# Deeper buffering of the output-projection weight staging and of the final combine-and-normalise phase

A Trainium2 kernel in raw Bass, reviewed for correctness before it was run.

## The reference

~~~python
import jax, jax.numpy as jnp
from jax import lax
import numpy as np
D_MODEL = 1024
BATCH = 1
SEQ = 2048
DEPTH = 1
CHUNK = 64
HEAD_DIM = 64
SB_WIDTH = D_MODEL // 2
N_SB_HEADS = SB_WIDTH // HEAD_DIM
POOL_WINDOWS = (2, 4, 8, 16)
N_POOL_GROUPS = len(POOL_WINDOWS)
POOL_WIDTH = D_MODEL // 2
POOL_GROUP_DIM = POOL_WIDTH // N_POOL_GROUPS
N_BRANCHES = 2
MIX_PROJ_WIDTH = 3 * SB_WIDTH + POOL_WIDTH + N_BRANCHES * D_MODEL
Q_BLOCK = 128
N_EXPERT_GROUPS = 4
EXPERTS_PER_GROUP = 8
N_EXPERTS = N_EXPERT_GROUPS * EXPERTS_PER_GROUP
TOP_K_INNER = 2
D_EXPERT = D_MODEL // 2
MOE_BLOCK = 256
N_MOD = 6
EPS = 1e-6
kernel_name = 'hybrid_stickbreak_pool_hmoe_block'
def rms_norm(x, g):
    xf = x.astype(jnp.float32)
    y = xf * lax.rsqrt(jnp.mean(xf * xf, axis=-1, keepdims=True) + EPS)
    return (y * g.astype(jnp.float32)).astype(x.dtype)
def modulate(h, shift, scale):
    return h * (1.0 + scale[:, None, :]) + shift[:, None, :]
def stick_breaking_attention(q, k, v):
    seq = q.shape[2]
    inv_sqrt_d = HEAD_DIM ** -0.5
    outs = []
    for blk in range(seq // Q_BLOCK):
        q0 = blk * Q_BLOCK
        kv = q0 + Q_BLOCK
        z = jnp.einsum('bhtd,bhsd->bhts', q[:, :, q0:kv], k[:, :, :kv]).astype(jnp.float32) * inv_sqrt_d
        t_pos = q0 + jnp.arange(Q_BLOCK)[:, None]
        s_pos = jnp.arange(kv)[None, :]
        past = s_pos < t_pos
        log_stay = jnp.where(past, jax.nn.log_sigmoid(-z), 0.0)
        log_between = lax.cumsum(log_stay, axis=3, reverse=True) - log_stay
        a = jnp.where(past, jnp.exp(jax.nn.log_sigmoid(z) + log_between), 0.0)
        outs.append(jnp.einsum('bhts,bhsd->bhtd', a.astype(v.dtype), v[:, :, :kv]))
    return jnp.concatenate(outs, axis=2)
def multiscale_pool(p):
    b, s, _ = p.shape
    pg = p.reshape(b, s, N_POOL_GROUPS, POOL_GROUP_DIM).astype(jnp.float32)
    cs = jnp.concatenate([jnp.zeros((b, 1, N_POOL_GROUPS, POOL_GROUP_DIM), jnp.float32),
                          jnp.cumsum(pg, axis=1)], axis=1)
    t = jnp.arange(s)
    outs = []
    for g, w in enumerate(POOL_WINDOWS):
        lo = jnp.maximum(t + 1 - w, 0)
        win_sum = cs[:, 1:, g] - cs[:, lo, g]
        count = (t + 1 - lo).astype(jnp.float32)
        outs.append(win_sum / count[None, :, None])
    pooled = jnp.stack(outs, axis=2)
    return (pooled - pg).astype(p.dtype)
def hybrid_mixer(h, w_in, pool_w, pool_scale, w_branch_sb, w_branch_pool, w_out):
    b, s, _ = h.shape
    proj = h @ w_in
    q, k, v, p, gate_sb, gate_pool = jnp.split(
        proj, [SB_WIDTH, 2 * SB_WIDTH, 3 * SB_WIDTH, 3 * SB_WIDTH + POOL_WIDTH,
               3 * SB_WIDTH + POOL_WIDTH + D_MODEL], axis=-1)
    def heads(a):
        return a.reshape(b, s, N_SB_HEADS, HEAD_DIM).transpose(0, 2, 1, 3)
    o_sb = stick_breaking_attention(heads(q), heads(k), heads(v))
    o_sb = o_sb.transpose(0, 2, 1, 3).reshape(b, s, SB_WIDTH)
    pooled = multiscale_pool(p).reshape(b, s, N_POOL_GROUPS, POOL_GROUP_DIM)
    o_pool = jnp.einsum('bsgc,gcd->bsgd', pooled, pool_w).reshape(b, s, POOL_WIDTH) * pool_scale
    merged = (jax.nn.sigmoid(gate_sb) * (o_sb @ w_branch_sb)
              + jax.nn.sigmoid(gate_pool) * (o_pool @ w_branch_pool))
    return merged @ w_out
def hierarchical_moe(h, w_rg, b_rg, w_re, b_re, w_gate, w_up, w_down):
    b, s, d = h.shape
    n = b * s
    t = h.reshape(n, d)
    rows = jnp.arange(n)
    grp_logits = (t @ w_rg).astype(jnp.float32) + b_rg.astype(jnp.float32)
    grp_prob = jax.nn.softmax(grp_logits, axis=-1)
    _, gsel = lax.top_k(grp_logits, 1)
    p_group = grp_prob[rows, gsel[:, 0]]
    exp_logits = jnp.einsum('nd,gde->nge', t, w_re).astype(jnp.float32) + b_re.astype(jnp.float32)
    in_group = exp_logits[rows, gsel[:, 0]]
    top_val, top_idx = lax.top_k(in_group, TOP_K_INNER)
    combine = p_group[:, None] * jax.nn.softmax(top_val, axis=-1)
    expert_id = gsel * EXPERTS_PER_GROUP + top_idx
    nk = n * TOP_K_INNER
    flat_e = expert_id.reshape(nk)
    flat_tok = jnp.repeat(rows, TOP_K_INNER)
    flat_w = combine.reshape(nk)
    order = jnp.argsort(flat_e)
    sorted_e = flat_e[order]
    counts = jnp.zeros((N_EXPERTS,), jnp.int32).at[flat_e].add(1)
    padded = ((counts + MOE_BLOCK - 1) // MOE_BLOCK) * MOE_BLOCK
    pad_end = jnp.cumsum(padded)
    pad_start = pad_end - padded
    start = jnp.cumsum(counts) - counts
    dest = pad_start[sorted_e] + (jnp.arange(nk) - start[sorted_e])
    n_slots = ((nk + MOE_BLOCK - 1) // MOE_BLOCK + N_EXPERTS) * MOE_BLOCK
    n_blocks = n_slots // MOE_BLOCK
    slot_tok = jnp.zeros((n_slots,), jnp.int32).at[dest].set(flat_tok[order])
    slot_w = jnp.zeros((n_slots,), flat_w.dtype).at[dest].set(flat_w[order])
    block_e = jnp.minimum(jnp.searchsorted(pad_end, jnp.arange(n_blocks) * MOE_BLOCK, side='right'),
                          N_EXPERTS - 1)
    xs = t[slot_tok].reshape(n_blocks, MOE_BLOCK, d)
    def expert_block(args):
        xb, e = args
        return (jax.nn.silu(xb @ w_gate[e]) * (xb @ w_up[e])) @ w_down[e]
    ys = lax.map(expert_block, (xs, block_e)).reshape(n_slots, d)
    out = jnp.zeros((n, d), t.dtype).at[slot_tok].add(ys * slot_w[:, None].astype(t.dtype))
    return out.reshape(b, s, d)
def setup_inputs(seed: int = 0) -> dict:
    key = jax.random.key(seed)
    ks = jax.random.split(key, 20)
    f32 = jnp.float32
    def nrm(k, shape, scale):
        return jax.random.normal(k, shape, f32) * scale
    L = DEPTH
    return {
        'x': nrm(ks[0], (BATCH, SEQ, D_MODEL), 1.0),
        'c': nrm(ks[1], (BATCH, D_MODEL), 1.0),
        'norm1_g': 1.0 + nrm(ks[2], (L, D_MODEL), 0.05),
        'norm2_g': 1.0 + nrm(ks[3], (L, D_MODEL), 0.05),
        'w_ada': nrm(ks[4], (L, D_MODEL, N_MOD * D_MODEL), 0.5 * D_MODEL ** -0.5),
        'b_ada': nrm(ks[5], (L, N_MOD * D_MODEL), 0.01),
        'w_in': nrm(ks[6], (L, D_MODEL, MIX_PROJ_WIDTH), D_MODEL ** -0.5),
        'pool_w': nrm(ks[7], (L, N_POOL_GROUPS, POOL_GROUP_DIM, POOL_GROUP_DIM), POOL_GROUP_DIM ** -0.5),
        'pool_scale': 1.0 + nrm(ks[8], (L, POOL_WIDTH), 0.1),
        'w_branch_sb': nrm(ks[9], (L, SB_WIDTH, D_MODEL), SB_WIDTH ** -0.5),
        'w_branch_pool': nrm(ks[10], (L, POOL_WIDTH, D_MODEL), POOL_WIDTH ** -0.5),
        'w_out': nrm(ks[11], (L, D_MODEL, D_MODEL), D_MODEL ** -0.5),
        'w_route_group': nrm(ks[12], (L, D_MODEL, N_EXPERT_GROUPS), D_MODEL ** -0.5),
        'b_route_group': nrm(ks[13], (L, N_EXPERT_GROUPS), 0.01),
        'w_route_expert': nrm(ks[14], (L, N_EXPERT_GROUPS, D_MODEL, EXPERTS_PER_GROUP), D_MODEL ** -0.5),
        'b_route_expert': nrm(ks[15], (L, N_EXPERT_GROUPS, EXPERTS_PER_GROUP), 0.01),
        'w_exp_gate': nrm(ks[16], (L, N_EXPERTS, D_MODEL, D_EXPERT), D_MODEL ** -0.5),
        'w_exp_up': nrm(ks[17], (L, N_EXPERTS, D_MODEL, D_EXPERT), D_MODEL ** -0.5),
        'w_exp_down': nrm(ks[18], (L, N_EXPERTS, D_EXPERT, D_MODEL), D_EXPERT ** -0.5),
        'norm_f_g': 1.0 + nrm(ks[19], (D_MODEL,), 0.05),
    }
def reference(x, c, norm1_g, norm2_g, w_ada, b_ada, w_in, pool_w, pool_scale,
              w_branch_sb, w_branch_pool, w_out, w_route_group, b_route_group,
              w_route_expert, b_route_expert, w_exp_gate, w_exp_up, w_exp_down, norm_f_g):
    c_act = jax.nn.silu(c)
    for layer in range(DEPTH):
        mods = c_act @ w_ada[layer] + b_ada[layer]
        shift1, scale1, gate1, shift2, scale2, gate2 = jnp.split(mods, N_MOD, axis=-1)
        h = modulate(rms_norm(x, norm1_g[layer]), shift1, scale1)
        x = x + gate1[:, None, :] * hybrid_mixer(
            h, w_in[layer], pool_w[layer], pool_scale[layer],
            w_branch_sb[layer], w_branch_pool[layer], w_out[layer])
        h = modulate(rms_norm(x, norm2_g[layer]), shift2, scale2)
        x = x + gate2[:, None, :] * hierarchical_moe(
            h, w_route_group[layer], b_route_group[layer], w_route_expert[layer],
            b_route_expert[layer], w_exp_gate[layer], w_exp_up[layer], w_exp_down[layer])
    return rms_norm(x, norm_f_g)
_drawn_inputs = setup_inputs
def setup_inputs(seed=0):
    import zlib
    import numpy as np
    out = dict(_drawn_inputs(seed))
    spreads = {}
    factors = {'norm1_g': 4.256,
     'norm2_g': 3.151,
     'b_ada': 4.518,
     'pool_scale': 3.355,
     'b_route_group': 8.0,
     'b_route_expert': 8.0}
    for name, (base, spread) in spreads.items():
        noise = np.random.default_rng([zlib.crc32(name.encode()), seed]).standard_normal(out[name].shape)
        drawn = base * np.exp(spread * noise) if base else spread * noise
        out[name] = __import__('jax').numpy.asarray(drawn.astype(out[name].dtype))
    for name, factor in factors.items():
        out[name] = (out[name] * factor).astype(out[name].dtype)
    return out
~~~

## The kernel before

This version passed the check below.

Parts that the change does not touch are left out, as marked.

~~~python
from contextlib import ExitStack
import concourse.bass as bass
from concourse import mybir
ALU = mybir.AluOpType
ACT = mybir.ActivationFunctionType
AX_X = mybir.AxisListType.X
F32 = mybir.dt.float32
I32 = mybir.dt.int32
U32 = mybir.dt.uint32
F32R = mybir.dt.float32r
ds = bass.ds
P = 128
SEQ, D = 2048, 1024
KD = D // P
TILES = SEQ // P
BANK = 512
HD = 64
SBW = D // 2
PAIRS = SBW // P
POOLW = D // 2
GROUPS = 4
WINDOWS = (2, 4, 8, 16)
PAD = 16
EPS = 1e-6
EG, EPG = 4, 8
NE = EG * EPG
F = D // 2
KF = F // P
BLOCKS = 2 * SEQ // P + NE
K_OFF, V_OFF, P_OFF, GS_OFF, GP_OFF = SBW, 2 * SBW, 3 * SBW, 3 * SBW + POOLW, 3 * SBW + POOLW + D
class Scope:
# ... lines 32 to 34 left out
    def sb(self, name, shape, dt=F32):
        return self.stack.enter_context(self.nc.sbuf_tensor(f"{self.tag}_{name}", shape, dt))
    def ps(self, name, shape, dt=F32):
        return self.stack.enter_context(self.nc.psum_tensor(f"{self.tag}_{name}", shape, dt))
    def sem(self, name):
        handle = self.stack.enter_context(self.nc.semaphore(f"{self.tag}_{name}"))
        self.numbers.append(handle.num)
        return handle
    def sems(self, name, n):
        return [self.sem(f"{name}{k}") for k in range(n)]
def clear_phase(nc):
# ... lines 46 to 79 left out
def modulation_phase(nc, ins, const, mod1, c_act):
    N = 2 * D // BANK
    WIDE = KD // 2
    with ExitStack() as stack:
# ... lines 84 to 97 left out
        def _(sp):
            for n in range(N):
                sp.dma_start(w[:, n], w_ada[:, :, n * BANK:(n + 1) * BANK]).then_inc(w_loaded[n], 16)
            sp.dma_start(mod1[:], ins["b_ada"][0:1, 0:2 * D].partition_broadcast(P)).then_inc(b_loaded, 16)
            sp.dma_start(g[:], ins["norm1_g"][0:1].partition_broadcast(P)).then_inc(g_loaded, 16)
# ... lines 103 to 108 left out
        def _(pe):
            pe.wait_ge(wide_done, WIDE)
            for n in range(N):
                pe.wait_ge(w_loaded[n], 16)
                for k in range(WIDE):
                    pe.matmul(out[:, n], c_wide[:, k], w[:, n, k], start=(k == 0), stop=False)
# ... lines 115 to 117 left out
        def _(dve):
# ... lines 119 to 129 left out
            for n in range(N):
                dve.wait_ge(w_loaded[n], 16)
                for k in range(WIDE, KD):
                    if k == WIDE:
# ... lines 134 to 145 left out
def front_phase(nc, ins, const, mod1, mod2, gate2, hT, opT_dram):
    CHUNKS, TC = SEQ // BANK, BANK // P
    RING = 4
    L = BANK + PAD
    with ExitStack() as stack:
        s = Scope(nc, stack, "fr")
        PARTS = ("high", "low")
# ... lines 153 to 197 left out
        def _(sp):
            def load_x(n):
                if n >= 2:
                    sp.wait_ge(scaled, n - 1)
                t = TILES - 1 - n
                sp.dma_start(x[:, n % 2], ins["x"][0, t * P:(t + 1) * P, :]).then_inc(x_loaded[n % 2], 16)
                if n < GROUPS:
                    if n >= 2:
                        sp.wait_ge(w_low, n - 1)
                    sp.dma_start(raw[:, n % 2], w_in[:, :, P_OFF + n * P:P_OFF + (n + 1) * P]).then_inc(raw_loaded[n % 2], 16)
                if n == GROUPS:
# ... lines 209 to 225 left out
        def _(pe):
# ... lines 227 to 233 left out
            def project(i, q):
                if i == 0 and q == 0:
                    pe.wait_ge(w_low, GROUPS)
                if i and q == 0:
                    pe.wait_ge(pT_done, i * (GROUPS + 1) - 1)
# ... lines 239 to 259 left out
        def _(act):
            def square(n):
                act.wait_ge(x_loaded[n % 2], 16 * (n // 2 + 1))
                if n >= 2:
                    act.wait_ge(rstd_done, n - 1)
# ... lines 265 to 268 left out
            def norm(n):
                if n + 1 < TILES:
                    square(n + 1)
                if n < GROUPS:
                    act.wait_ge(raw_loaded[n % 2], 16 * (n // 2 + 1))
                    act.copy(w[0][:, n], raw[:, n % 2]).then_inc(w_high, 1)
                t = TILES - 1 - n
                act.wait_ge(turn_done, n + 1)
                act.copy(hT[:, :, t * P:(t + 1) * P], turned[:].rearrange("p (k t) -> p k t", k=KD)).then_inc(hT_done, 1)
            def project(i, q):
                act.wait_ge(hT_done, (i + 1) * TC)
                for k in (2 * q, 2 * q + 1):
                    n = i * KD + k
                    if n >= RING:
                        act.wait_ge(piece_used, n - RING + 1)
                    act.copy(piece[0][:, n % RING], hT[:, k, tokens(i)]).then_inc(piece_high, 1)
            def take(i):
                act.wait_ge(piece_used, (i + 1) * KD)
                if i >= 2:
                    act.wait_ge(mean_done, (i - 1) * GROUPS)
                for g in range(GROUPS):
                    act.copy(pT[:, i % 2, g, 0:BANK], proj[:, g]).then_inc(pT_done, 1)
                if i:
                    act.wait_ge(pT_done, i * (GROUPS + 1) - 1)
                    act.copy(pT[:, i % 2, :, BANK:L], pT[:, 1 - i % 2, :, 0:PAD]).then_inc(pT_done, 1)
            def finish(i, g):
                n = i * GROUPS + g
# ... lines 296 to 312 left out
        def _(dve):
            done = 0
            def chained(ins_):
# ... lines 316 to 318 left out
                dve.wait_ge(sums_done, done)
            def low(out, source, high, sem):
                dve.tensor_tensor(out, source, high.bitcast(F32), ALU.subtract).then_inc(sem, 1)
            def norm(n):
# ... lines 323 to 331 left out
            def norm_ahead(n):
                if n + 1 < TILES:
                    norm(n + 1)
                if n < GROUPS:
                    dve.wait_ge(w_high, n + 1)
                    low(w[1][:, n], raw[:, n % 2], w[0][:, n], w_low)
            def project(i, q):
# ... lines 339 to 370 left out
def attention_phase(nc, ins, const, hT, o_dram, c_act, mod2, gate2, w_loaded):
    CHUNK = BANK // P
    CHUNKS = SEQ // BANK
    RING = 3
# ... lines 375 to 378 left out
    N = len(steps)
    PIECES = CHUNKS * KD
    last_step = {q: n for n, (q, _, _, _, last) in enumerate(steps) if last}
    PIECES_AT = (24, 27, 30)
    with ExitStack() as stack:
        s = Scope(nc, stack, "att")
        PARTS = ("high", "low")
# ... lines 386 to 419 left out
        def _(pool):
            STEPS, COLS2, COLS = 5, 3 * D // PAIRS, D // PAIRS
            PIECES_ADA = (COLS2 + COLS) // P
            def ada_sums(g):
                for u in range(PIECES_ADA):
                    in_mod2, v = u < COLS2 // P, u - COLS2 // P
                    at, part = ((g * COLS2 + (2 * D + u * P), mod2[:, ds(g * COLS2 + u * P, P)]) if in_mod2 else
                                (g * COLS + (5 * D + v * P), gate2[:, ds(g * COLS + v * P, P)]))
                    pool.dma_start(raw[:], w_ada[:, :, ds(at, P)]).then_inc(w_loaded, 16)
                    pool.wait_ge(w_loaded, g * (16 * (3 + PIECES_ADA)) + 16 * (u + 1))
                    done = u * STEPS
                    def step(out, a, b, op=ALU.add):
# ... lines 432 to 438 left out
                    step(part, part, raw[:, 0])
            pool.wait_ge(w_low, 3)
            ada_sums(0)
            with pool.Fori(1, PAIRS) as g:
                for j, off in enumerate((0, K_OFF, V_OFF)):
                    pool.wait_ge(w_low, g * 3 + j)
                    pool.dma_start(raw[:], w_in[:, :, ds(g * P + off, P)]).then_inc(w_loaded, 16)
                    pool.wait_ge(w_loaded, g * (16 * (3 + PIECES_ADA)) + (16 * (j + 1) - 48))
                    pool.wait_ge(piece_used, g * PIECES + RING)
                    pool.nop(nofuse=True)
                    pool.tensor_copy(w[0][:, j], raw[:]).then_inc(w_high, 1)
                    pool.wait_ge(w_high, g * 3 + (j + 1))
                    pool.tensor_tensor(w[1][:, j], raw[:], w[0][:, j].bitcast(F32), ALU.subtract).then_inc(w_low, 1)
                pool.wait_ge(w_low, g * 3 + 3)
                ada_sums(g)
        @block.tensor
        def _(pe):
            pe.sem_inc(piece_used, RING)
            pe.wait_ge(v_pad, 1)
            with pe.Fori(0, PAIRS) as g:
                pe.wait_ge(w_low, g * 3 + 3)
                def turn_dv(c):
                    pe.wait_ge(dvT_done, g * CHUNKS + (c + 1))
# ... lines 462 to 537 left out
        def _(act):
            def split_piece(g, n):
                act.wait_ge(piece_used, g * PIECES + (n + 1))
                act.copy(piece[0][:, n % RING], columns(n)).then_inc(piece_high, 1)
            def take(g, c):
                tokens = slice(c * BANK, (c + 1) * BANK)
                act.wait_ge(piece_used, g * PIECES + (RING + KD * (c + 1)))
                q_bank, k_bank, v_bank = banks[c % 2]
                for h in range(2):
                    act.copy(q_sides[h][side(h), tokens], q_bank[side(h)]).then_inc(high_done, 1)
                for h in range(2):
                    act.copy(k_twice[h][side(h), tokens], k_bank[side(h)]).then_inc(high_done, 1)
                for h in range(2):
                    act.copy(k_twice[h][side(h, other=True), tokens], k_bank[side(h)]).then_inc(high_done, 1)
                act.copy(vT[:, tokens], v_bank).then_inc(high_done, 1)
                if c >= 2:
                    copy_dv(g, c - 2)
            def copy_dv(g, c):
                act.wait_ge(dv_turned, g * CHUNKS + (c + 1))
                act.copy(dv[:, c * CHUNK:(c + 1) * CHUNK].rearrange("p t n -> p (t n)"), acc[:, c % 2]).then_inc(dv_done, 1)
            for j, off in enumerate((0, K_OFF, V_OFF)):
                act.dma_start(raw0[j], w_in[:, :, off:off + P]).then_inc(w0_loaded[j], 16)
            for j in range(3):
                act.wait_ge(w0_loaded[j], 16)
                act.copy(w[0][:, j], raw0[j]).then_inc(w_high, 1)
            for n in range(RING):
                split_piece(0, n)
            with act.Fori(0, PAIRS) as g:
# ... lines 566 to 577 left out
                for n in range(N):
# ... lines 579 to 584 left out
                    for h in range(2):
                        act.wait_ge(turn_done, at(g, n, h))
                        if n >= 2:
                            act.wait_ge(pv_done, at(g, n - 2, h))
                        act.copy(prodT[n % 2][h][:, 0:m * P], turned[:, h, 0:m * P]).then_inc(prodT_done, 1)
        @block.vector
        def _(dve):
            def low(out, source, high):
                return dve.tensor_tensor(out, source, high.bitcast(F32), ALU.subtract)
            def split_piece(g, n):
                dve.wait_ge(piece_high, g * PIECES + (n + 1))
                low(piece[1][:, n % RING], columns(n), piece[0][:, n % RING]).then_inc(piece_low, 1)
            def take(g, c):
                tokens = slice(c * BANK, (c + 1) * BANK)
                q_bank, k_bank, _ = banks[c % 2]
                dve.wait_ge(high_done, g * (7 * CHUNKS) + (7 * c + 2))
                for h in range(2):
                    low(q_sides[h][side(h, other=True), tokens], q_bank[side(h)], q_sides[h][side(h), tokens]).then_inc(low_done, 1)
                dve.wait_ge(high_done, g * (7 * CHUNKS) + (7 * c + 6))
                for h in range(2):
                    low(k_low[side(h), tokens], k_bank[side(h)], k_twice[h][side(h), tokens]).then_inc(low_done, 1)
                if c >= 1:
                    step_v(g, c - 1)
# ... lines 608 to 616 left out
            for j in range(3):
                dve.wait_ge(w_high, j + 1)
                low(w[1][:, j], raw0[j], w[0][:, j]).then_inc(w_low, 1)
            for n in range(RING):
                split_piece(0, n)
# ... lines 622 to 661 left out
def branches_phase(nc, ins, const, hT, o_dram, opT_dram, mT_dram):
    NB, TB, KS = SEQ // BANK, BANK // P, SBW // P
    UNITS = 2 * KD
    with ExitStack() as stack:
        s = Scope(nc, stack, "mix")
        PARTS = ("high", "low")
# ... lines 668 to 688 left out
        def _(sp):
            with sp.Fori(0, NB) as b:
                with sp.Fori(0, KD) as d:
                    for j, (off, wbr) in enumerate(((GS_OFF, w_sb), (GP_OFF, w_pl))):
                        sp.wait_ge(w_low, b * UNITS + 2 * d + (j + 1))
                        sp.dma_start(raw_g[:, j], w_in[:, :, ds(d * P + off, P)]).then_inc(w_loaded[j], 16)
                        sp.dma_start(raw_b[:, j], wbr[:, :, ds(d * P, P)]).then_inc(w_loaded[j], 16)
        @block.gpsimd
        def _(pool):
# ... lines 698 to 705 left out
        def _(pe):
# ... lines 707 to 714 left out
            def gate_product(b, d, j, first=False):
                n = b * UNITS + 2 * d + j
                pe.wait_ge(w_low, n + 3)
                pe.wait_ge(gate_done, n + 1)
                before = (lambda k: pe.wait_ge(hT_low, b * KD + (k + 1))) if first and j == 0 else None
# ... lines 720 to 774 left out
        def _(act):
            def split(n, j, i):
                act.wait_ge(w_loaded[j], i * 32 + 32)
                act.wait_ge(branch_mm, n + 1)
                act.copy(wg[j][0][:], raw_g[:, j]).then_inc(w_high, 1)
                act.copy(wb[j][0][:], raw_b[:, j]).then_inc(w_high, 1)
            def split_hT(b):
                act.wait_ge(gate_mm, b * UNITS + 1)
                for k in range(KD):
                    act.copy(hTb[0][:, k], columns(b, k)).then_inc(hT_high, 1)
            def start(b):
                act.wait_ge(branch_mm, b * UNITS + 2)
                for t in range(TB):
                    act.wait_ge(turn_done, b * TB + (TB + t + 1))
                    act.copy(oT[0][:, :, t * P:(t + 1) * P], turned[:, t].rearrange("p (k t) -> p k t", k=KS)).then_inc(oT_high, 1)
                for k in range(KS):
                    act.wait_ge(op_loaded[k % 2], b * (8 * KS) + 16 * (k // 2 + 1))
                    act.copy(opT[0][:, k], op[:, k % 2]).then_inc(opT_high, 1)
            def unit(b, d, j):
                n = b * UNITS + 2 * d + j
# ... lines 795 to 806 left out
        def _(dve):
            def low(out, source, high, done):
                dve.tensor_tensor(out, source, high.bitcast(F32), ALU.subtract).then_inc(done, 1)
            def split(n, j, i):
                dve.wait_ge(w_high, 2 * n + 1)
                dve.tensor_tensor(wg[j][1][:], raw_g[:, j], wg[j][0][:].bitcast(F32), ALU.subtract).then_inc(wg_low, 1)
                dve.wait_ge(w_high, 2 * n + 2)
                dve.wait_ge(wg_low, n + 1)
                dve.tensor_tensor(wb[j][1][:], raw_b[:, j], wb[j][0][:].bitcast(F32), ALU.subtract).then_inc(w_low, 1)
            def split_hT(b):
                for k in range(KD):
                    dve.wait_ge(hT_high, b * KD + (k + 1))
                    low(hTb[1][:, k], columns(b, k), hTb[0][:, k], hT_low)
            def start(b):
                for t in range(TB):
                    dve.wait_ge(oT_high, b * TB + (t + 1))
                    low(oT[1][:, :, t * P:(t + 1) * P], turned[:, t].rearrange("p (k t) -> p k t", k=KS),
                        oT[0][:, :, t * P:(t + 1) * P], oT_low)
                for k in range(KS):
                    dve.wait_ge(opT_high, b * KS + (k + 1))
                    low(opT[1][:, k], op[:, k % 2], opT[0][:, k], opT_low)
            def unit(b, d, j):
                n = b * UNITS + 2 * d + j
                dve.wait_ge(gate_done, n + 3)
                dve.wait_ge(branch_mm, n + 3)
                dve.tensor_tensor(gate[:, j], gate[:, j], branch_ps[:, j], ALU.mult).then_inc(part_done, 1)
                if j == 1:
                    dve.wait_ge(part_done, n + 3)
                    dve.wait_ge(stored, b * (16 * KD) + d * 16 + 16)
                    dve.tensor_tensor(mT[:], gate[:, 0], gate[:, 1], ALU.add).then_inc(mT_done, 1)
            dve.sem_inc(w_low, 2)
            dve.sem_inc(opT_low, 2)
            dve.sem_inc(part_done, 2)
            dve.sem_inc(mT_done, 1)
            all_units(dve, split_hT, start, unit, split, lambda b, d: None, True)
def output_phase(nc, ins, const, mod2, gate2, logits, mT_dram, x2_dram, h2_dram):
    with ExitStack() as stack:
        s = Scope(nc, stack, "out")
        PARTS = ("high", "low")
        raw_w = s.sb("raw_w", [P, 2, D])
        w = [s.sb(f"w_{part}", [P, KD, D], F32R) for part in PARTS]
        raw_m = s.sb("raw_m", [P, 2, KD, P])
        mT = [[s.sb(f"mT{u}_{part}", [P, KD, P], F32R) for part in PARTS] for u in range(2)]
        x, h, scaled_out = s.sb("x", [P, 2, D]), s.sb("h", [P, 2, D]), s.sb("scaled_out", [P, D])
        hT = [s.sb(f"hT{u}", [P, KD, P]) for u in range(2)]
        wr = s.sb("wr", [P, KD, EG + NE])
        bias = s.sb("bias", [P, EG + NE])
        junk = s.sb("junk", [P, D])
        ssq, rms, rstd = s.sb("ssq", [P, 2]), s.sb("rms", [P, 2]), s.sb("rstd", [P, 2])
        proj = s.ps("proj", [P, 2, D])
        turned = s.ps("turned", [P, KD * P])
        routed = s.ps("routed", [P, 2, BANK])
        w_loaded, m_loaded, x_loaded, wr_loaded = s.sems("w_loaded", 2), s.sems("m_loaded", 2), s.sems("x_loaded", 2), s.sem("wr_loaded")
        w_high, w_low, m_high, m_low = s.sem("w_high"), s.sem("w_low"), s.sem("m_high"), s.sem("m_low")
        x2_stored, h_stored = s.sems("x2_stored", 2), s.sems("h_stored", 2)
        proj_done, gate_done, x2_done = s.sem("proj_done"), s.sem("gate_done"), s.sem("x2_done")
        ssq_done, rms_done, rstd_done, h_done = s.sem("ssq_done"), s.sem("rms_done"), s.sem("rstd_done"), s.sem("h_done")
        normed, turn_done, hT_done, route_done, logits_done = (s.sem("normed"), s.sem("turn_done"), s.sem("hT_done"),
                                                               s.sem("route_done"), s.sem("logits_done"))
        gate1, shift, scale = mod2[:, 0:D], mod2[:, D:2 * D], mod2[:, 2 * D:3 * D]
        g2 = h[:, 0]
        MODS = 4 * D // BANK
        mod_summed, g_loaded, scale_done = s.sem("mod_summed"), s.sem("g_loaded"), s.sem("scale_done")
        mod_done = s.sems("mod_done", 2)
        def mod(m):
            at = m * BANK
            return mod2[:, at:at + BANK] if at < 3 * D else gate2[:, at - 3 * D:at - 3 * D + BANK]
        w_out = ins["w_out"][0].rearrange("(k p) n -> p k n", p=P)
        merged = mT_dram.rearrange("(k p) t -> p k t", p=P)
        block = stack.enter_context(nc.Block())
        @block.gpsimd
        def _(pool):
            def load(i, u):
                pool.wait_ge(m_low, 2 * i + (u + 1))
                pool.dma_start(raw_m[:, u], merged[:, :, ds(i * (2 * P) + u * P, P)]).then_inc(m_loaded[u], 16)
                pool.wait_ge(normed, 2 * i + (u + 1))
                pool.wait_ge(x2_stored[u], i * 16 + 16)
                pool.dma_start(x[:, u], ins["x"][0, ds(i * (2 * P) + u * P, P), :]).then_inc(x_loaded[u], 16)
            with pool.Fori(0, TILES // 2) as i:
                for u in range(2):
                    load(i, u)
        @block.sync
        def _(sp):
            for k in range(KD):
                if k >= 2:
                    sp.wait_ge(w_low, k - 1)
                sp.dma_start(raw_w[:, k % 2], w_out[:, k]).then_inc(w_loaded[k % 2], 16)
            sp.dma_start(g2, ins["norm2_g"][0:1].partition_broadcast(P)).then_inc(g_loaded, 16)
            sp.dma_start(wr[:, :, 0:EG], ins["w_route_group"][0].rearrange("(k p) n -> p k n", p=P)).then_inc(wr_loaded, 16)
            for g in range(EG):
                sp.dma_start(wr[:, :, EG + g * EPG:EG + (g + 1) * EPG],
                             ins["w_route_expert"][0, g].rearrange("(k p) n -> p k n", p=P)).then_inc(wr_loaded, 16)
            sp.dma_start(bias[:, 0:EG], ins["b_route_group"][0:1].partition_broadcast(P)).then_inc(wr_loaded, 16)
            sp.dma_start(bias[:, EG:], ins["b_route_expert"][0:1].rearrange("a g e -> a (g e)").partition_broadcast(P)).then_inc(wr_loaded, 16)
            for u in range(2):
                sp.sem_inc(x2_stored[u], 16)
                sp.sem_inc(h_stored[u], 16)
            with sp.Fori(0, TILES // 2) as i:
                for u in range(2):
                    sp.wait_ge(x2_done, 2 * i + (u + 2))
                    sp.dma_start(x2_dram[ds(i * (2 * P) + u * P, P), :], x[:, u]).then_inc(x2_stored[u], 16)
                    sp.wait_ge(h_done, 2 * i + (u + 1))
                    sp.dma_start(h2_dram[ds(i * (2 * P) + u * P, P), :], h[:, u]).then_inc(h_stored[u], 16)
            for u in range(2):
                sp.wait_ge(x2_stored[u], 16 + 8 * TILES)
                sp.wait_ge(h_stored[u], 16 + 8 * TILES)
        @block.tensor
        def _(pe):
            def project(i, u, first=False):
                pe.wait_ge(m_low, 2 * i + (u + 3))
                pe.wait_ge(gate_done, 2 * i + (u + 1))
                for k in range(KD):
                    if first:
                        pe.wait_ge(w_low, k + 1)
                    for a, b in ((0, 0), (0, 1), (1, 0)):
                        for c in range(D // BANK):
# ... lines 923 to 948 left out
            turn(0, 0)
            pe.wait_ge(wr_loaded, 16 * (EG + 3))
            with pe.Fori(1, TILES // 2) as i:
                project(i, 0)
# ... lines 953 to 958 left out
            route(TILES // 2 - 1, 0)
            route(TILES // 2 - 1, 1)
        @block.scalar
        def _(act):
            def split(i, u):
                act.wait_ge(m_loaded[u], i * 16 + 16)
                act.wait_ge(proj_done, 2 * i + (u + 1))
                act.copy(mT[u][0][:], raw_m[:, u]).then_inc(m_high, 1)
            def square(i, u):
                act.wait_ge(x2_done, 2 * i + (u + 2))
                act.activation(junk[:], x[:, u], ACT.Square, accum_out=ssq[:, u:u + 1]).then_inc(ssq_done, 1)
                act.wait_ge(ssq_done, 2 * i + (u + 1))
                act.activation(rms[:, u:u + 1], ssq[:, u:u + 1], ACT.Sqrt, bias=const["eps"][:],
                               scale=1.0 / D).then_inc(rms_done, 1)
            def copy_hT(i, u):
                act.wait_ge(turn_done, 2 * i + (u + 3))
                act.wait_ge(route_done, 2 * i + (u + 1))
                act.copy(hT[u][:].rearrange("p k t -> p (k t)"), turned[:]).then_inc(hT_done, 1)
            act.sem_inc(hT_done, 1)
            for m in range(0, MODS, 2):
                act.wait_ge(mod_summed, m + 1)
                act.copy(mod(m), turned[:, 0:BANK]).then_inc(mod_done[0], 1)
            split(0, 0)
            for k in range(KD):
                act.wait_ge(w_loaded[k % 2], 16 * (k // 2 + 1))
                act.copy(w[0][:, k], raw_w[:, k % 2]).then_inc(w_high, 1)
            split(0, 1)
            square(0, 0)
            split(1, 0)
            with act.Fori(0, TILES // 2 - 2) as i:
                square(i, 1)
                copy_hT(i, 0)
                split(i + 1, 1)
                square(i + 1, 0)
                copy_hT(i, 1)
                split(i + 2, 0)
            i = TILES // 2 - 2
            square(i, 1)
            copy_hT(i, 0)
            split(i + 1, 1)
            square(i + 1, 0)
            copy_hT(i, 1)
            square(i + 1, 1)
            copy_hT(i + 1, 0)
            copy_hT(i + 1, 1)
        @block.vector
        def _(dve):
            def low(out, source, high, done):
                dve.tensor_tensor(out, source, high.bitcast(F32), ALU.subtract).then_inc(done, 1)
            def split(i, u):
                dve.wait_ge(m_high, 2 * i + (u + 1))
                low(mT[u][1][:], raw_m[:, u], mT[u][0][:], m_low)
            def add(i, u):
                dve.wait_ge(proj_done, 2 * i + (u + 3))
                dve.wait_ge(x2_done, 2 * i + (u + 1))
                dve.tensor_tensor(scaled_out[:], proj[:, u], gate1, ALU.mult).then_inc(gate_done, 1)
                dve.wait_ge(gate_done, 2 * i + (u + 3))
                dve.wait_ge(x_loaded[u], i * 16 + 16)
                dve.tensor_tensor(x[:, u], x[:, u], scaled_out[:], ALU.add).then_inc(x2_done, 1)
            def normalise(i, u):
                dve.wait_ge(rms_done, 2 * i + (u + 1))
                dve.reciprocal(rstd[:, u:u + 1], rms[:, u:u + 1]).then_inc(rstd_done, 1)
                dve.wait_ge(rstd_done, 2 * i + (u + 1))
                dve.wait_ge(turn_done, 2 * i + (u + 1))
                dve.wait_ge(h_stored[u], i * 16 + 16)
                dve.scalar_tensor_tensor(h[:, u], x[:, u], rstd[:, u:u + 1], scale, ALU.mult, ALU.mult).then_inc(normed, 1)
                dve.wait_ge(normed, 2 * i + (u + 3))
                dve.tensor_tensor(h[:, u], h[:, u], shift, ALU.add).then_inc(h_done, 1)
            def take(i, u):
                dve.wait_ge(route_done, 2 * i + (u + 3))
                dve.tensor_tensor(logits[:, ds(2 * i + u, 1), :].rearrange("p a n -> p (a n)"), routed[:, u, 0:EG + NE],
                                  bias[:], ALU.add).then_inc(logits_done, 1)
            dve.sem_inc(m_low, 2)
            dve.sem_inc(gate_done, 2)
            dve.sem_inc(x2_done, 1)
            dve.sem_inc(normed, 2)
            dve.sem_inc(logits_done, 2)
            for m in range(1, MODS, 2):
                dve.wait_ge(mod_summed, m + 1)
                dve.tensor_copy(mod(m), turned[:, BANK:2 * BANK]).then_inc(mod_done[1], 1)
            split(0, 0)
            for k in range(KD):
                dve.wait_ge(w_high, k + 1)
                low(w[1][:, k], raw_w[:, k % 2], w[0][:, k], w_low)
            split(0, 1)
            dve.wait_ge(wr_loaded, 16 * (EG + 3))
            for u in range(2):
                dve.wait_ge(mod_done[u], MODS // 2)
            dve.wait_ge(g_loaded, 16)
            dve.scalar_tensor_tensor(scale, scale, 1.0, g2, ALU.add, ALU.mult).then_inc(scale_done, 1)
            dve.wait_ge(scale_done, 1)
            add(0, 0)
            normalise(0, 0)
            split(1, 0)
            add(0, 1)
            normalise(0, 1)
            split(1, 1)
            with dve.Fori(1, TILES // 2 - 1) as i:
                add(i, 0)
                normalise(i, 0)
                split(i + 1, 0)
                take(i - 1, 0)
                add(i, 1)
                normalise(i, 1)
                split(i + 1, 1)
                take(i - 1, 1)
            i = TILES // 2 - 1
            add(i, 0)
# ... lines 1067 to 1074 left out
def dispatch_phase(nc, const, logits, weight, slot, tables):
    T = TILES
# ... lines 1077 to 1207 left out
def experts_phase(nc, ins, const, gate2, tables, h2_dram, y_dram):
    ZERO_COLS = 256
    HALF = KD * F // 2
    PIECES = 6
    GATE, UP, DOWN = (0, 1), (2, 3), (4, 5)
    ON_POOL = (3, 5)
    with ExitStack() as stack:
# ... lines 1215 to 1280 left out
        def split_low(eng, c, o):
            eng.wait_ge(high_done[c], o)
            eng.tensor_tensor(low[:, c], raw[:, c], high[:, c].bitcast(F32), ALU.subtract).then_inc(low_done[c], 1)
        @block.gpsimd
        def _(pool):
# ... lines 1286 to 1370 left out
        def _(act):
            def split_high(c, o):
                act.wait_ge(raw_loaded[c], 16 * o)
                act.copy(high[:, c], raw[:, c]).then_inc(high_done[c], 1)
            def split_down(n):
                with act.If(is_new(act, n)):
# ... lines 1377 to 1389 left out
            def copy_hT(n, u):
                act.wait_ge(turn_done, n + 3)
                act.wait_ge(up_done, n + 1)
                act.copy(hT[u][0][:].rearrange("p k t -> p (k t)"), turned[:]).then_inc(hT_high, 1)
            def copy_act_hT(n):
                act.wait_ge(turn2_done, n + 1)
                act.wait_ge(down_done, n + 2)
                act.copy(act_hT[0][:].rearrange("p k t -> p (k t)"), turned2[:]).then_inc(act_hT_high, 1)
            def store(n, u):
                act.wait_ge(y_done, n + 2)
# ... lines 1400 to 1458 left out
                    dve.wait_ge(turn2_done, n)
                dve.tensor_tensor(act_h[:], gated[:], up[:], ALU.mult).then_inc(act_done, 1)
                if not last:
                    split_piece(n + 1, UP[:1])
                if not first:
                    take(n - 1, 1 - u, i - 1 + u)
            dve.memset(zero[:], 0.0).then_inc(zero_set, 1)
            for c in GATE + UP[:1] + DOWN[:1]:
                dve.sem_inc(low_done[c], 1)
            dve.sem_inc(hT_low, 1)
            dve.sem_inc(gated_done, 1)
            dve.sem_inc(act_done, 1)
            dve.sem_inc(act_hT_low, 1)
            dve.sem_inc(y_done, 1)
            copy_hT(0, 0)
            for c in GATE + UP[:1]:
                split_low(dve, c, 1)
            more = all_blocks(dve, work)
            copy_act_hT(2 * more + 1)
            split_down(2 * more + 1)
            take(2 * more + 1, 1, more)
def final_phase(nc, ins, const, weight, slot, x2_dram, y_dram, out):
    with ExitStack() as stack:
        s = Scope(nc, stack, "fin")
        B = 3
        ya = [s.sb(f"ya{u}", [P, D]) for u in range(B)]
        yb = [s.sb(f"yb{u}", [P, D]) for u in range(B)]
        x, res = s.sb("x", [P, B, D]), s.sb("res", [P, B, D])
        g, junk = s.sb("g", [P, D]), s.sb("junk", [P, D])
        ssq, rms, rstd = s.sb("ssq", [P, TILES]), s.sb("rms", [P, TILES]), s.sb("rstd", [P, TILES])
        x_loaded, y_loaded, g_loaded, stored = s.sems("x_loaded", B), s.sems("y_loaded", B), s.sem("g_loaded"), s.sems("stored", B)
        first_done, sum_done, x3_done, ssq_done = s.sem("first_done"), s.sem("sum_done"), s.sem("x3_done"), s.sem("ssq_done")
        rms_done, rstd_done, res_done = s.sem("rms_done"), s.sem("rstd_done"), s.sem("res_done")
        block = stack.enter_context(nc.Block())
        @block.gpsimd
        def _(pool):
            for t in range(TILES):
                if t >= B:
                    pool.wait_ge(x3_done, t - B + 1)
                for j, y in enumerate((ya, yb)):
                    pool.indirect_dma_start(y[t % B][:], None, y_dram,
                                            bass.IndirectOffsetOnAxis(ap=slot[:, j, t:t + 1], axis=0)).then_inc(y_loaded[t % B], 16)
        @block.sync
        def _(sp):
            sp.dma_start(g[:], ins["norm_f_g"].unsqueeze(0).partition_broadcast(P)).then_inc(g_loaded, 16)
            for t in range(TILES):
                if t >= B:
                    sp.wait_ge(res_done, t - B + 1)
                    sp.dma_start(out[0, (t - B) * P:(t - B + 1) * P, :], res[:, t % B]).then_inc(stored[t % B], 16)
                sp.dma_start(x[:, t % B], x2_dram[t * P:(t + 1) * P, :]).then_inc(x_loaded[t % B], 16)
            for t in range(TILES - B, TILES):
                sp.wait_ge(res_done, t + 1)
# ... lines 1511 to 1528 left out
        def _(dve):
            def combine(t):
# ... lines 1531 to 1533 left out
                dve.wait_ge(sum_done, t + 1)
                dve.wait_ge(x_loaded[u], 16 * (t // B + 1))
                dve.tensor_tensor(x[:, u], x[:, u], yb[u][:], ALU.add).then_inc(x3_done, 1)
            def normalise(t):
# ... lines 1538 to 1550 left out
def hybrid_layer_kernel(nc, ins, out):
    Scope.numbers = []
    o_dram = nc.dram_tensor("o_rows", [SEQ, SBW], F32, kind="Internal").ap()
    opT_dram = nc.dram_tensor("opT_rows", [POOLW, SEQ], F32, kind="Internal").ap()
    mT_dram = nc.dram_tensor("mT_rows", [D, SEQ], F32, kind="Internal").ap()
    x2_dram = nc.dram_tensor("x2_rows", [SEQ, D], F32, kind="Internal").ap()
    h2_dram = nc.dram_tensor("h2_rows", [SEQ, D], F32, kind="Internal").ap()
    y_dram = nc.dram_tensor("y_rows", [(BLOCKS + 1) * P, D], F32, kind="Internal").ap()
    with ExitStack() as stack:
# ... lines 1560 to 1565 left out
        gate2 = s.sb("gate2", [P, D])
        w_loaded = s.sem("w_loaded")
        Scope.numbers = []
        c_act = s.sb("c_act", [P, KD])
# ... lines 1570 to 1572 left out
        with nc.sbuf_tensor("mod2", [P, 3 * D], F32) as mod2:
            with nc.sbuf_tensor("hT", [P, KD, SEQ], F32) as hT:
                with nc.sbuf_tensor("mod1", [P, 2 * D], F32) as mod1:
# ... lines 1576 to 1587 left out
_INS = ["x", "c", "norm1_g", "norm2_g", "w_ada", "b_ada", "w_in", "pool_w", "pool_scale", "w_branch_sb",
        "w_branch_pool", "w_out", "w_route_group", "b_route_group", "w_route_expert", "b_route_expert",
        "w_exp_gate", "w_exp_up", "w_exp_down", "norm_f_g"]
def kernel(**inputs):
# ... lines 1592 to 1596 left out
    for name in _INS:
# ... lines 1598 to 1602 left out
        ins[name] = nc.dram_tensor(f"in_{name}", a.shape, mybir.dt.from_np(a.dtype), kind="ExternalInput").ap()
    out = nc.dram_tensor("out_rows", (1, SEQ, D), F32, kind="ExternalOutput").ap()
# ... lines 1605 to 1608 left out
~~~

## The change

The change gives the loads more room to run ahead in two phases. In `output_phase` the staging buffer for `w_out` grows from two row-block slots to four, with one load semaphore per slot. In `final_phase` the ring depth `B` rises from 3 to 6, so that gathers of expert rows, loads of `x2` and stores of the result overlap more tiles of compute. The arithmetic and the order of the compute operations on each engine stay as they were.

~~~diff
--- before.py
+++ after.py
@@ -842,9 +842,10 @@
 def output_phase(nc, ins, const, mod2, gate2, logits, mT_dram, x2_dram, h2_dram):
     with ExitStack() as stack:
         s = Scope(nc, stack, "out")
         PARTS = ("high", "low")
-        raw_w = s.sb("raw_w", [P, 2, D])
+        WSLOTS = 4
+        raw_w = s.sb("raw_w", [P, WSLOTS, D])
         w = [s.sb(f"w_{part}", [P, KD, D], F32R) for part in PARTS]
         raw_m = s.sb("raw_m", [P, 2, KD, P])
         mT = [[s.sb(f"mT{u}_{part}", [P, KD, P], F32R) for part in PARTS] for u in range(2)]
         x, h, scaled_out = s.sb("x", [P, 2, D]), s.sb("h", [P, 2, D]), s.sb("scaled_out", [P, D])
@@ -855,9 +856,9 @@
         ssq, rms, rstd = s.sb("ssq", [P, 2]), s.sb("rms", [P, 2]), s.sb("rstd", [P, 2])
         proj = s.ps("proj", [P, 2, D])
         turned = s.ps("turned", [P, KD * P])
         routed = s.ps("routed", [P, 2, BANK])
-        w_loaded, m_loaded, x_loaded, wr_loaded = s.sems("w_loaded", 2), s.sems("m_loaded", 2), s.sems("x_loaded", 2), s.sem("wr_loaded")
+        w_loaded, m_loaded, x_loaded, wr_loaded = s.sems("w_loaded", WSLOTS), s.sems("m_loaded", 2), s.sems("x_loaded", 2), s.sem("wr_loaded")
         w_high, w_low, m_high, m_low = s.sem("w_high"), s.sem("w_low"), s.sem("m_high"), s.sem("m_low")
         x2_stored, h_stored = s.sems("x2_stored", 2), s.sems("h_stored", 2)
         proj_done, gate_done, x2_done = s.sem("proj_done"), s.sem("gate_done"), s.sem("x2_done")
         ssq_done, rms_done, rstd_done, h_done = s.sem("ssq_done"), s.sem("rms_done"), s.sem("rstd_done"), s.sem("h_done")
@@ -887,11 +888,11 @@
                     load(i, u)
         @block.sync
         def _(sp):
             for k in range(KD):
-                if k >= 2:
-                    sp.wait_ge(w_low, k - 1)
-                sp.dma_start(raw_w[:, k % 2], w_out[:, k]).then_inc(w_loaded[k % 2], 16)
+                if k >= WSLOTS:
+                    sp.wait_ge(w_low, k - WSLOTS + 1)
+                sp.dma_start(raw_w[:, k % WSLOTS], w_out[:, k]).then_inc(w_loaded[k % WSLOTS], 16)
             sp.dma_start(g2, ins["norm2_g"][0:1].partition_broadcast(P)).then_inc(g_loaded, 16)
             sp.dma_start(wr[:, :, 0:EG], ins["w_route_group"][0].rearrange("(k p) n -> p k n", p=P)).then_inc(wr_loaded, 16)
             for g in range(EG):
                 sp.dma_start(wr[:, :, EG + g * EPG:EG + (g + 1) * EPG],
@@ -979,10 +980,10 @@
                 act.wait_ge(mod_summed, m + 1)
                 act.copy(mod(m), turned[:, 0:BANK]).then_inc(mod_done[0], 1)
             split(0, 0)
             for k in range(KD):
-                act.wait_ge(w_loaded[k % 2], 16 * (k // 2 + 1))
-                act.copy(w[0][:, k], raw_w[:, k % 2]).then_inc(w_high, 1)
+                act.wait_ge(w_loaded[k % WSLOTS], 16 * (k // WSLOTS + 1))
+                act.copy(w[0][:, k], raw_w[:, k % WSLOTS]).then_inc(w_high, 1)
             split(0, 1)
             square(0, 0)
             split(1, 0)
             with act.Fori(0, TILES // 2 - 2) as i:
@@ -1038,9 +1039,9 @@
                 dve.tensor_copy(mod(m), turned[:, BANK:2 * BANK]).then_inc(mod_done[1], 1)
             split(0, 0)
             for k in range(KD):
                 dve.wait_ge(w_high, k + 1)
-                low(w[1][:, k], raw_w[:, k % 2], w[0][:, k], w_low)
+                low(w[1][:, k], raw_w[:, k % WSLOTS], w[0][:, k], w_low)
             split(0, 1)
             dve.wait_ge(wr_loaded, 16 * (EG + 3))
             for u in range(2):
                 dve.wait_ge(mod_done[u], MODS // 2)
@@ -1479,9 +1480,9 @@
             take(2 * more + 1, 1, more)
 def final_phase(nc, ins, const, weight, slot, x2_dram, y_dram, out):
     with ExitStack() as stack:
         s = Scope(nc, stack, "fin")
-        B = 3
+        B = 6
         ya = [s.sb(f"ya{u}", [P, D]) for u in range(B)]
         yb = [s.sb(f"yb{u}", [P, D]) for u in range(B)]
         x, res = s.sb("x", [P, B, D]), s.sb("res", [P, B, D])
         g, junk = s.sb("g", [P, D]), s.sb("junk", [P, D])
~~~

## The check

The check is the build for the chip, then a run in the instruction-level simulator with its race detector on. The run must end, and the outputs must be finite and agree with the reference within bounds. The ways it can end:

A. it passes
B. a data race: two accesses to the same memory (SBUF, PSUM or DRAM) that nothing orders, a PSUM bank conflict among them
C. a semaphore race: a wait that different increments can meet, or an increment or clear that is not ordered with a wait and can change what the wait sees
D. deadlock or hang: instructions wait on each other for ever, whether the build finds the cycle, the simulator stops, or the run times out
E. NaN or inf turns up in an output or on the way
F. wrong values: finite, but they differ from the reference by more than the check allows
G. a read of memory that was never written or still holds another tile's data, or an access out of bounds
H. the build refuses the kernel: no space, an operand or instruction that the hardware rules do not allow, or a check of the builder such as low-precision accumulation
I. the chip stops the program with an error

## The review, before the run

**`raw_w` in `output_phase`.** SP writes slot `k % WSLOTS`. ACT reads it in `act.copy(w[0][:, k], raw_w[:, k % WSLOTS])`, and DVE reads it in `low(w[1][:, k], raw_w[:, k % WSLOTS], ...)`. DVE runs after `dve.wait_ge(w_high, k + 1)`, so `w_low` reaching j+1 covers both reads of block j.

SP reloads only after `sp.wait_ge(w_low, k - WSLOTS + 1)`. For k = 4..7 this is w_low >= 1..4, which are blocks 0..3, the slots' previous occupants. No read is left unordered.

**`w_loaded`.** There are four semaphores with two loads each over `KD` = 8. ACT waits for `16 * (k // WSLOTS + 1)`: 16 for k = 0..3 and 32 for k = 4..7. A slot's second load is issued only after the first was consumed, so no partial increment of the second can satisfy the first wait. This respects the rule on the Trainium skill's page "DMA: Bandwidth & Descriptors" that in-flight transfers need their own semaphores. The three indexing sites and the semaphore list all use `WSLOTS`.

**SP's later work moves earlier.** The load of `g2 = h[:, 0]` now follows w_low >= 4 instead of 6. The only visible consumer before `h` is rewritten is the `scale` operation, which waits on `g_loaded`. `normalise(0, 0)` follows `scale_done` on the same engine. The seven router and bias loads still match `16 * (EG + 3)` = 112. The `sem_inc` priming on SP still precedes its loop.

**Deadlock in `output_phase`.** Up to its priming of `x2_stored`, SP waits only on `w_low`. That needs the modulation copies, `split(0, 0)` and the first loads, and none of these depends on SP's later instructions except `w_loaded`. Pool's first `x` load waits for the primed `x2_stored`, which SP reaches after w_low >= 4. DVE produces that before `add(0, 0)` needs `x_loaded`. No cycle appears.

**`final_phase` ring.** For t >= 6 Pool waits for `x3_done` >= t-5, so tile t-6 has been combined. The x3 addition follows `sum_done`, so the earlier `ya` and `yb` reads have finished. SP waits for `res_done` >= t-5 before it stores tile t-6 from `res[:, t % B]` and reloads `x[:, t % B]`. `res_done` follows the last reads of that `x`.

Slots are visited by tiles {0,6,12}, {1,7,13}, {2,8,14}, {3,9,15}, {4,10} and {5,11}. The visible wait `16 * (t // B + 1)` matches three or two loads per slot. The tail loop `range(TILES - B, TILES)` covers 10..15 and the main loop stores 0..9, so all 16 tiles are stored once.

**Least-trusted place.** The tail waits on `stored`, the ACT body, the start of `combine` and the body of `normalise` are not shown. A literal 3 there would break the change. The old depth also divided 16 unevenly (6, 5, 5), so the old waits already had to handle unequal counts, and every visible expression is written with `B`.

**Space.** `output_phase` holds about 137 KiB per partition after the change: w 64, raw_w 16, mT 16, x/h/scaled_out 20, raw_m 8, hT 8, junk 4 and small tensors. `mod2`, `gate2` and `logits` add about 18. The 64 KiB outer `hT` cannot be live here. With it, the version that passed would already need about 212 KiB, against the roughly 208 usable that the skill's "SBUF — State Buffer" page gives.

`final_phase` needs four groups of 24 KiB plus 8 KiB, about 104 KiB. Semaphores rise to 34 and 26 in these phases, far below 256. PSUM is untouched.

**Clear logic and queues.** Each new semaphore is recorded through `Scope.sem`. Up to twelve row gathers can be outstanding on Pool, each over 128 rows, which is a modest descriptor load.

**Numerics.** The operations and their inputs are unchanged. Every new slot is loaded before it is read.

Chances: A 92%, B 2%, C 1.5%, D 1.5%, E 0.3%, F 0.7%, G 0.5%, H 1.2%, I 0.3%.

Forecast: A

## The result

The version passed the check.

## Which parts matter

Each of these was run through the same check:

- the change without its part at lines 859 to 859 (from `w_loaded, m_loaded, x_loaded, wr_loaded = s.sems("w_loaded", 2), s.sem`) of the kernel before: was refused by the build ("IndexError: list index out of range /   line 1606, in kernel: hybrid_layer_kernel(nc, ins, out) /   line 1582, in hybrid_layer_kernel: output_phase(nc, ins, const, mod2, gate2, logits, mT_dram, x2_dram, h2_dram)")
- the change without its part at lines 891 to 893 (from `if k >= 2:`) of the kernel before: deadlocked ("DeadlockException: Deadlock detected! / simulate(): machine quiescent with 53 timeline(s) still parked — deadlock: /   core 0 I-10309: parked on SemWait { wait: SyncWait { sync_type: semaphore, id: 207, ant_name: Some("out_x2_stored0"), wait_mode: sem_ge_reg, wait_value: None, wait_reg: Some("Pool_tmp_6562") }, receive_overhead_ns: 8 }")
- the change without its part at lines 983 to 984 (from `act.wait_ge(w_loaded[k % 2], 16 * (k // 2 + 1))`) of the kernel before: deadlocked ("DeadlockException: Deadlock detected! / simulate(): machine quiescent with 49 timeline(s) still parked — deadlock: /   core 0 I-10306: parked on SemWait { wait: SyncWait { sync_type: semaphore, id: 218, ant_name: Some("out_normed"), wait_mode: sem_ge_reg, wait_value: None, wait_reg: Some("Pool_tmp_6551") }, receive_overhead_ns: 8 }")

## Why

As far as the printed lines show, the change keeps one rule in both rings: a slot is refilled only after its last reader has counted past it.

**`raw_w`.** SP waits `sp.wait_ge(w_low, k - WSLOTS + 1)`, so the loads of blocks 4 to 7 wait for 1 to 4 lows. DVE takes each low after `dve.wait_ge(w_high, k + 1)`. One `w_low` count therefore covers both ACT's copy and DVE's subtract on the old block. Each `w_loaded` semaphore receives 16 twice, and ACT waits for 16 and then 32.

Three runs show that the semaphore list, the loader and ACT's copy must change together.

- **Semaphore list left at two.** SP reaches `w_loaded[k % WSLOTS]` with k = 2, and the build stops with `IndexError: list index out of range`.

- **SP's loads left at `k % 2`.** Only `w_loaded[0]` and `w_loaded[1]` are raised.
  - ACT copies blocks 0 and 1, then waits for ever at k = 2 on `w_loaded[2]`. `w_high` stays at 2.
  - DVE stops at its wait for 3, with `w_low` at 2.
  - SP's old wait at k = 4 asks for 3, so SP stops there. Its `sp.sem_inc(x2_stored[u], 16)` comes later in its code and is never reached.
  - Pool in `load(0, 0)` passes its `m_low` and `normed` waits on the primed counts, then parks on `x2_stored[0]`. The message names that semaphore, although the missing increment is that of `w_loaded[2]`.

- **ACT's copy left at `k % 2`.**
  - At k = 2 ACT asks `w_loaded[0]` for 32. SP's load of block 4 supplies that, since `w_low` has reached 1. ACT then copies slot 0, which by then holds block 4. Block 3 passes the same way, through block 5.
  - At k = 4 ACT asks `w_loaded[0]` for 48, but SP raises it to 32 at most. ACT parks before `add(0, 0)` can run on DVE, which is itself stopped at `w_high` 5.
  - SP finishes its loads and primes `x2_stored`, so Pool completes trip 0.
  - In trip 1, u = 0, `m_low` is 3 (two primed plus `split(0, 0)`), but `normed` must reach 3 and stays at the primed 2. The message names `out_normed`.
  - The wrong blocks copied at k = 2 and 3 never reach an output, because the deadlock comes first.

**DVE's slot index.** `low(w[1][:, k], raw_w[:, k % WSLOTS], ...)` has no semaphore indexed by slot. Left at `k % 2`, it would subtract from the wrong block at k = 2, 3, 6 and 7. That could not show as a missing count, and slot 0 or 1 might be under reload. Not run.

**`B = 6`.** The visible loops are written in `B`. Pool waits for `x3_done` of tile t-6, and the DVE lines order that addition after `sum_done`. SP stores tiles 0 to 9 in its main loop, and the tail covers 10 to 15. Slots 0 to 3 take three tiles and slots 4 and 5 take two. No run isolates this line; only the whole version's pass covers it.

**Not settled.** The waits on `stored` and the start of `combine` are left out above, so how `res` and the gather buffers are guarded there rests on the pass. The pass shows that the build found space. No timing is shown, so whether the extra depth saves any time is unknown.

## On a chip

The pass does not settle how Pool's queue behaves with up to twelve gathers outstanding instead of six: the Trainium skill's page "Debugging Trainium Hangs" lists too many descriptors for the SBUF carveout on that queue as a cause of hangs. Nothing shown counts these gathers' descriptors against that space, and no chip run is shown.

## The review in hindsight

The forecast was right. The deciding step was matching SP's `k - WSLOTS + 1` against ACT's `16 * (k // WSLOTS + 1)` with real values, and noting that the indexing sites and the semaphore list all use `WSLOTS`. The runs with the semaphore list, the loader or ACT's copy left behind failed exactly on that agreement. The deadlock paragraph also named the path from `w_low` through SP's priming of `x2_stored` to Pool, which is where the run with the old loader parked.

One argument is looser than it reads. "Semaphores rise to 34 and 26 in these phases, far below 256" compares a phase's own count with the 256 on the core, of which some are reserved. The messages give `out_x2_stored0` id 207 and `out_normed` id 218. They stand at places 14 and 25 in the phase's list, so consecutive numbering puts the phase at 194 to 227. That fits, but the room left below 256 is 28 ids at most if numbering only climbs. The semaphores already held should have been part of the count. The build accepted it, so the forecast did not suffer.

## What to carry to other kernels

When a ring's depth changes, check as one set the semaphore list, the producer's slot and reuse wait, and every consumer's slot and count. A mismatch in the list stopped the build, and mismatches in the producer or the ACT consumer deadlocked. In a deadlock report, follow the named wait back to the first increment that never comes: here Pool was named on `x2_stored0` and `normed`, while the broken counts were those of `w_loaded`. A consumer whose slot index has no semaphore of its own deserves a separate look, since a wrong slot there leaves every count correct.
